# A change to a kernel

A Trainium2 kernel in Tile. Each change is traced through the code before it is run; then its result is given, and at the end why.

## The inputs

From the reference program:

~~~python
D_MODEL = 1024
BATCH = 1
SEQ = 256
DEPTH = 1
HG_HEADS = 4
HG_KDIM = 128
HG_VDIM = 128
HG_KWIDTH = HG_HEADS * HG_KDIM
HG_WIDTH = HG_HEADS * HG_VDIM
DA_HEADS = 4
DA_HEAD_DIM = 64
DA_WIDTH = DA_HEADS * 2 * DA_HEAD_DIM
MIX_WIDTH = HG_WIDTH + DA_WIDTH
IN_SIZES = (HG_KWIDTH, HG_KWIDTH, HG_WIDTH, HG_WIDTH, DA_WIDTH, DA_WIDTH, DA_WIDTH)
IN_WIDTH = sum(IN_SIZES)
D_FF = -(-8 * D_MODEL // (3 * 256)) * 256
CHUNK = 64
Q_BLOCK = 128
EPS = 1e-6
N_MOD = 6
GLA_HEADS = 4
GLA_DK = 128
GLA_DV = 256
GLA_QK = GLA_HEADS * GLA_DK
GLA_V = GLA_HEADS * GLA_DV
GLA_GATE_RANK = 16
GLA_GATE_TEMP = 16.0
RET_HEADS = 4
RET_DK = 256
RET_DV = 512
RET_QK = RET_HEADS * RET_DK
RET_V = RET_HEADS * RET_DV
ROPE_BASE = 10000.0
IN_SPLITS = (GLA_QK, GLA_QK, GLA_V, GLA_V, GLA_GATE_RANK, RET_QK, RET_QK, RET_V, RET_V, D_MODEL, D_MODEL)
D_IN = sum(IN_SPLITS)
N_GROUPS = 4
EXPERTS_PER_GROUP = 8
N_EXPERTS = N_GROUPS * EXPERTS_PER_GROUP
TOP_K_IN_GROUP = 2
EXPERT_HIDDEN = 512
def setup_inputs(seed=0):
    out = dict(first_inputs(seed))
    for name, value in second_inputs(seed + 1).items():
        if name != "x":
            out[name + "_2"] = value
    return out
def setup_inputs(seed=0):
    import zlib
    import numpy as np
    out = dict(_drawn_inputs(seed))
    spreads = {}
    factors = {'hgrn_gnorm_w': 3.169,
     'diff_lambda_k1': 5.668,
     'diff_lambda_q2': 5.68,
     'diff_subln_w': 7.13,
     'norm2_w': 5.772,
     'gla_norm_w_2': 11.398,
     'ret_norm_w_2': 11.847,
     'router_group_b_2': 9.086,
     'norm_ffn_w_2': 3.438,
     'router_expert_b_2': 8.0}
    for name, (base, spread) in spreads.items():
        noise = np.random.default_rng([zlib.crc32(name.encode()), seed]).standard_normal(out[name].shape)
        drawn = base * np.exp(spread * noise) if base else spread * noise
        out[name] = __import__('jax').numpy.asarray(drawn.astype(out[name].dtype))
    for name, factor in factors.items():
        out[name] = (out[name] * factor).astype(out[name].dtype)
    return out
~~~

## The kernel

This version passes the check below. Parts that the changes do not touch are left out, as marked.

~~~python
from contextlib import ExitStack
import concourse.bass as bass
import concourse.tile as tile
from concourse import mybir
from concourse._compat import with_exitstack
F32 = mybir.dt.float32
F32R = mybir.dt.float32r
I32 = mybir.dt.int32
AF = mybir.ActivationFunctionType
ALU = mybir.AluOpType
AX = mybir.AxisListType
PSUM = bass.MemoryType.PSUM
EPS = 1e-6
D = 1024
T = 256
DFF = 2816
LEVELS = (32, 16, 8, 4, 2, 1, 0)
NE = 32
# ... lines 19 to 24 stand in the diff
C_IOTA = C_TRI + 128
C_REV = C_IOTA + 64
# ... lines 27 to 33 stand in the diff
    c = np.zeros((128, C_N), np.float32)
    i = np.arange(128)
    c[:, C_ID:C_ID + 128] = np.eye(128)
    s, t = i[:, None], i[None, :]
    for n, m in enumerate(LEVELS):
        if m:
            k = (s // (2 * m) == t // (2 * m)) & (s % (2 * m) < m)
# ... lines 41 to 49 stand in the diff
        c[:, C_DECAY + 256 * h:C_DECAY + 256 * (h + 1)] = np.where(rel >= 0, np.exp(lg * np.maximum(rel, 0)) / 16.0, 0.0)
    c[:, C_TRI:C_TRI + 128] = s < t
    c[:, C_IOTA:C_IOTA + 64] = np.arange(64)
    c[:, C_REV:C_REV + 4] = 4 - np.arange(4)
    c[:, C_REV + 4:C_REV + 36] = 32 - np.arange(32)
    f = np.float32
    c[:, C_THETA] = f(1.0) / (f(10000.0) ** np.linspace(0.0, 1.0, 128, dtype=f))
# ... lines 57 to 63 stand in the diff
class Net:
    def __init__(self, ctx, tc, t, out, cap=64, dbg=None):
        self.tc, self.nc, self.t, self.out, self.cap = tc, tc.nc, t, out, cap
        self.dbg = dbg or {}
        ent = ctx.enter_context
        self.const = ent(tc.tile_pool(name="const", bufs=1))
        self.small = ent(tc.tile_pool(name="small", bufs=1))
        self.ps = ent(tc.tile_pool(name="ps", bufs=8, space=PSUM))
        self.st = ent(tc.tile_pool(name="st", bufs=NST))
# ... lines 73 to 75 left out
    def psum(self):
        return self.ps.tile([128, 512], F32, name="acc")[:, :]
    def w4(self, dt=F32, n=1024):
        return self.p4.tile([128, n], dt, name="w4", tag="w4")[:, :]
    def w2(self, dt=F32, n=512):
        return self.p2.tile([128, n], dt, name="w2", tag="w2")[:, :]
    def sm(self, n=4):
        assert n <= 16
        t = self.small.tile([128, 16], F32, name="sm", tag="sm", bufs=24)
        return t[:, :n]
# ... lines 86 to 90 left out
    def split_w(self, src, shape):
        nc = self.nc
        n = shape[0] * shape[1] * (shape[2] if len(shape) > 2 else 1)
        h = self.ph.tile([128, 2048], F32R, name="wh", tag="wh")
        l = self.ph.tile([128, 2048], F32R, name="wl", tag="wl")
# ... lines 96 to 99 left out
        hv, lv = h[:, :n].rearrange(pat, **kw), l[:, :n].rearrange(pat, **kw)
# ... lines 101 to 115 left out
        for _ in range(n):
# ... lines 117 to 121 left out
    def drain(self, g=None):
        while self.bg if g is None else g in self.bg:
            self.pump()
    def unit_b(self, st, x, c0, nk, outs, first, last, rot=False):
        nc = self.nc
        if rot:
            h, l = self.split_w(st.rearrange("p c (e two) -> p c two e", two=2), (nk, 2, 128))
        else:
            h, l = self.split_w(st, (nk, 256))
        for f, o in enumerate(outs):
            for c in range(nk):
                ws = slice(c * 256 + f * 128, c * 256 + (f + 1) * 128)
                nc.tensor.matmul(o, h[:, ws], x.h[c0 + c], start=first and c == 0, stop=False)
                nc.tensor.matmul(o, h[:, ws], x.l[c0 + c], start=False, stop=False)
                nc.tensor.matmul(o, l[:, ws], x.h[c0 + c], start=False, stop=last and c == nk - 1)
    def load_b(self, w, col):
        return self.load(w[:, col:col + 256].rearrange("(c p) n -> p c n", p=128), 8, 256)
    def proj_b(self, w, col, ncol, x, cb, rot=False, rate=1):
        for u in range(ncol // 256):
            st = self.load_b(w, col + 256 * u)
            p = self.psum()
# ... lines 143 to 168 stand in the diff
            for j in range(2):
                c = c0 + j
                for t in ts:
                    xh, xl = x.h[c][:, t * 128:(t + 1) * 128], x.l[c][:, t * 128:(t + 1) * 128]
                    s = [slice(j * 1024 + q * 512, j * 1024 + (q + 1) * 512) for q in range(2)]
                    for q in qs:
                        nc.tensor.matmul(p[t][q], xh, h[:, s[q]], start=c == 0, stop=False)
                        nc.tensor.matmul(p[t][q], xh, l[:, s[q]], start=False, stop=False)
                    for q in qs:
                        nc.tensor.matmul(p[t][q], xl, h[:, s[q]], start=False, stop=c == nk - 1)
        held = []
        for g in range(0, nk, 2):
            st = self.load(w[g * 128:(g + 2) * 128, :].rearrange("(c p) n -> p c n", p=128), 2, 1024)
            h, l = self.split_w(st, (2, 1024))
            if g + 4 >= nk:
                held.append((g, h, l))
# ... lines 185 to 190 stand in the diff
                    block(c0, h, l, (t,), (q,))
                cb(t, q, p[t][q])
    def rstd(self, ss, n, w):
        nc = self.nc
        v, r = self.sm(w), self.sm(w)
        nc.vector.tensor_scalar(v, ss, 1.0 / n, EPS, op0=ALU.mult, op1=ALU.add)
        nc.gpsimd.tensor_tensor(r, v, self.neghalf[:, :w], op=ALU.pow)
        return r
    def square_sum(self, h, junk):
        ss = self.sm(2)
        for q in range(2):
            s = slice(q * 512, (q + 1) * 512)
            self.nc.scalar.activation(junk[:, s], h[:, s], AF.Square, accum_out=ss[:, q:q + 1])
        return ss
    def mean_eps(self, ss, mul=None):
        nc = self.nc
        v = self.sm(1)
# ... lines 208 to 210 left out
        nc.vector.tensor_scalar(v, v, 1.0 / D, EPS, op0=ALU.mult, op1=ALU.add)
# ... lines 212 to 236 left out
    def norm_cols(self, ps, scale, shift=None, x=None, c0=0, c1=8):
        nc = self.nc
        x = x or self.new_xt(8)
        for c in range(c0, c1, 2):
            p = ps[c // 2]
            u = self.w2() if shift is not None else None
            for i in range(2):
                k = c + i
                pi = p[:, i * 256:(i + 1) * 256]
                if shift is None:
                    nc.scalar.activation(x.h[k], pi, AF.Copy, scale=scale(k))
                    nc.vector.scalar_tensor_tensor(x.l[k], pi, scale(k), x.h[k].bitcast(F32), op0=ALU.mult, op1=ALU.subtract)
                else:
                    ui = u[:, i * 256:(i + 1) * 256]
                    nc.scalar.activation(x.h[k], pi, AF.Identity, scale=scale(k), bias=shift(k))
                    nc.vector.tensor_scalar(ui, pi, scale(k), shift(k), op0=ALU.mult, op1=ALU.add)
                    nc.vector.tensor_sub(x.l[k], ui, x.h[k].bitcast(F32))
        return x
    def bcast_row(self, ap, n, dt=F32):
        return bass.AP(tensor=ap.tensor, offset=ap.offset, ap=[[0, 128], [1, n]])
    def setup(self):
# ... lines 258 to 287 stand in the diff
        self.neghalf = self.const.tile([128, 16], F32, name="neghalf")
        nc.vector.memset(self.neghalf, -0.5)
# ... lines 290 to 304 stand in the diff
        nc.scalar.activation(s, self.c("c", 0, 8), AF.Silu)
        self.spad = self.const.tile([128, 8, 32], F32, name="spad")
        nc.vector.memset(self.spad, 0.0)
        nc.vector.tensor_copy(self.spad[:, :, 0:1], s[:, :, None])
        self.modc = self.const.tile([128, 4, 8], F32, name="modc")
        self.a1 = self.const.tile([128, 8], F32, name="a1")
        self.modn = {}
    def gate_tile(self, part):
        g = self.w4()
        a = self.t["b_ada"]
        self.nc.sync.dma_start(g, bass.AP(tensor=a.tensor, offset=a.offset + part * 1024, ap=[[0, 128], [1, 1024]]))
        self.modn[part] = g
    def ada01(self, half):
        nc, t = self.nc, self.t
        ms = []
        for part in (1, 0):
            c0 = part * 1024 + half * 512
            p = self.psum()
            for k in range(2):
                st = self.load(t["w_ada"][0, k * 512:(k + 1) * 512, c0:c0 + 512].rearrange("(c p) n -> p c n", p=128), 4, 512)
                for j in range(4):
                    nc.tensor.matmul(p[32 * j:32 * (j + 1), :], self.spad[:, 4 * k + j, :], st[:, j, :],
                                     start=k == 0, stop=k == 1, tile_position=(0, 32 * j))
            m = self.w2()
            nc.scalar.activation(m, p, AF.Copy)
            ms.append((part, m))
        yield
        q = self.psum()
# ... lines 333 to 338 stand in the diff
                nc.vector.scalar_tensor_tensor(self.a1[:, s], self.modc[:, 1, s], 1.0, self.c("norm1_w", half * 4, 4), op0=ALU.add, op1=ALU.mult)
        yield
    def ada(self, part):
        nc, t = self.nc, self.t
        col = {0: 0, 1: 1, 3: 2, 4: 3}
        if part in (2, 5):
            self.gate_tile(part)
        late = None
        for half in range(2):
            c0 = part * 1024 + half * 512
            hs = slice(half * 512, (half + 1) * 512)
            p = self.psum()
            for k in range(2):
                st = self.load(t["w_ada"][0, k * 512:(k + 1) * 512, c0:c0 + 512].rearrange("(c p) n -> p c n", p=128), 4, 512)
                for j in range(4):
                    nc.tensor.matmul(p[32 * j:32 * (j + 1), :], self.spad[:, 4 * k + j, :], st[:, j, :],
                                     start=k == 0, stop=k == 1, tile_position=(0, 32 * j))
            m = self.w2()
            nc.scalar.activation(m, p, AF.Copy)
            yield
            def finish(m=m, hs=hs, half=half):
                q = self.psum()
                if part in (2, 5):
                    g = self.modn[part]
                    nc.tensor.matmul(q, self.ones, m, start=True, stop=True)
                    nc.vector.tensor_add(g[:, hs], g[:, hs], q)
                else:
# ... lines 366 to 372 stand in the diff
        late()
    def decay_scores(self, q, k, b, es, out):
        nc = self.nc
        f = lambda a, n: a.rearrange("p (b i) -> p b i", i=n)
        at = [self.w2() for _ in range(2)]
        out += at
        for a in at:
            nc.gpsimd.memset(a, 0.0)
        gk, gq = self.w4(), self.w4()
        b64 = f(b, 64)
        nc.vector.tensor_sub(f(gk, 64), b64, b64[:, :, 63:64].to_broadcast([128, 16, 64]))
        nc.scalar.activation(gk, gk, AF.Exp, scale=-es)
        nc.scalar.activation(gq, b, AF.Exp, scale=es)
        eb = self.sm(16)
        nc.scalar.activation(eb, b64[:, :, 63], AF.Exp, scale=es)
        nc.vector.tensor_mul(gk, gk, k)
        yield
        nc.vector.tensor_mul(gq, gq, q)
        sx = self.w2()
        g3 = lambda a, h, c: a[:, h * 256 + c * 64:h * 256 + (c + 1) * 64]
        for h in range(4):
            nc.vector.tensor_scalar(sx[:, h * 64:(h + 1) * 64], g3(gk, h, 0), eb[:, h * 4 + 1:h * 4 + 2], None, op0=ALU.mult)
# ... lines 395 to 426 left out
        for n, m in enumerate(LEVELS):
            nxt = factors(LEVELS[n + 1]) if n + 1 < len(LEVELS) else None
# ... lines 429 to 431 left out
            for i in range(2):
                if p is None or not m:
                    p = self.psum()
                for h in range(4):
                    o = i * 256 + h * 64 if m else h * 128
                    for half in range(2):
# ... lines 438 to 444 left out
                        nc.tensor.matmul(p[half * 64:(half + 1) * 64, o:o + w], left, right, start=True, stop=True,
                                         tile_position=(0, 64 * half))
# ... lines 447 to 466 left out
    def gated(self, ps, nh, gate):
        nc = self.nc
        per = nh // len(ps)
        dv = 512 // per
        ss = self.sm(nh)
        for b, p in enumerate(ps):
            sq = self.w2()
            nc.scalar.activation(sq, p, AF.Square)
            nc.vector.tensor_reduce(ss[:, b * per:(b + 1) * per], sq.rearrange("p (h v) -> p h v", h=per), axis=AX.X, op=ALU.add)
        r = self.rstd(ss, dv, nh)
        ys = []
        for b, p in enumerate(ps):
            y = self.w2()
            if gate is None:
                nc.vector.tensor_mul(y.rearrange("p (h v) -> p h v", h=per), p.rearrange("p (h v) -> p h v", h=per),
                                     r[:, b * per:(b + 1) * per, None].to_broadcast([128, per, dv]))
            else:
                for h in range(per):
                    s = slice(h * dv, (h + 1) * dv)
                    nc.vector.scalar_tensor_tensor(y[:, s], p[:, s], r[:, b * per + h:b * per + h + 1], gate(b)[:, s],
                                                   op0=ALU.mult, op1=ALU.mult)
            ys.append(y)
        return ys
    def to_xt(self, y, w, dst, c0, i):
        nc = self.nc
        n = w.shape[1]
        p = self.psum()
        for j in range(4):
            nc.tensor.transpose(p[:, j * 128:(j + 1) * 128], y[:, j * 128:(j + 1) * 128], self.ident)
        v = lambda a: a.rearrange("p (c t) -> p c t", c=4)
        hi, lo = [v(a)[:, :, i * 128:(i + 1) * 128] for a in (dst.h4[c0 // 4], dst.l4[c0 // 4])]
        if n <= 2:
            for j in range(n):
                e = slice(j, 4, n)
                nc.scalar.activation(hi[:, e, :], v(p)[:, e, :], AF.Copy, scale=w[:, j:j + 1])
                nc.vector.scalar_tensor_tensor(lo[:, e, :], v(p)[:, e, :], w[:, j:j + 1], hi[:, e, :].bitcast(F32),
                                               op0=ALU.mult, op1=ALU.subtract)
        else:
# ... lines 505 to 513 stand in the diff
            x.l4.append(l)
            for j in range(4):
                x.add(h[:, j * 256:(j + 1) * 256], l[:, j * 256:(j + 1) * 256])
        return x
# ... lines 518 to 536 stand in the diff
        def on_f(i, p):
            s = slice(i * 512, (i + 1) * 512)
            nc.scalar.activation(f[:, s], p, AF.Sigmoid)
            for j in range(2):
                hd = 2 * i + j
                s = slice(hd * 256, (hd + 1) * 256)
                nc.vector.tensor_scalar(f[:, s], f[:, s], olb[:, hd:hd + 1], lb[:, hd:hd + 1], op0=ALU.mult, op1=ALU.add)
# ... lines 544 to 563 stand in the diff
        for half in range(2):
            for _ in cols:
                break
# ... lines 567 to 580 stand in the diff
                    if not n:
                        nc.scalar.activation(f, f, AF.Ln)
                        b = self.cumsum(f)
# ... lines 584 to 597 stand in the diff
                for hd in range(4):
                    self.apply_scores(res[:2], res[2], i, hd, o[:, hd * 128:(hd + 1) * 128],
                                      lambda tt, hd=hd: v[:, tt * 512 + hd * 128:tt * 512 + (hd + 1) * 128])
                os.append(o)
# ... lines 602 to 614 stand in the diff
        nc.vector.tensor_reduce(lm[:, 0:2], lv[:, 0:2, :], axis=AX.X, op=ALU.add)
        nc.scalar.activation(lm[:, 2:4], lm[:, 0:2], AF.Exp)
        nc.vector.tensor_sub(lm[:, 4:5], lm[:, 3:4], lm[:, 2:3])
        nc.vector.tensor_scalar(lm[:, 5:6], lm[:, 4:5], 0.2, None, op0=ALU.subtract)
        nlam = self.const.tile([128, 1], F32, name="nlam")
        p = self.psum()
        nc.tensor.matmul(p[:, 0:1], self.ones[0:1, :], lm[:, 5:6], start=True, stop=True)
        nc.vector.tensor_copy(nlam, p[:, 0:1])
# ... lines 623 to 687 stand in the diff
                y = self.w2()
# ... lines 689 to 695 stand in the diff
        nc.vector.scalar_tensor_tensor(a2, self.modc[:, 3, :], 1.0, self.c("norm2_w", 0, 8), op0=ALU.add, op1=ALU.mult)
        g2 = self.ada(5)
        next(g2)
        tr = self.norm_tr(self.norm_rows(h))
        u = self.norm_cols(tr, lambda k_: a2[:, k_:k_ + 1], lambda k_: self.modc[:, 2, k_:k_ + 1])
        self.bg.append(g2)
        ff = XT()
        for g0 in range(0, DFF, 256):
            n = 256
            sg = []
            def on_g(i, p):
                s = self.w2()
                nc.scalar.activation(s, p, AF.Silu)
                sg.append(s)
            def on_u(i, p):
                s = sg[i]
                nc.vector.tensor_mul(s, s, p)
                x = self.w4(F32R)
                self.split_x(x[:, :512], x[:, 512:], s)
                for j in range(2):
                    ff.add(x[:, j * 256:(j + 1) * 256], x[:, 512 + j * 256:512 + (j + 1) * 256])
            self.proj_b(t["w_ffn_gate"][0], g0, n, u, on_g)
# ... lines 718 to 726 left out
        for i in range(2):
# ... lines 728 to 735 left out
            r2 = self.inv_sqrt(self.mean_eps(s2, rr))
# ... lines 737 to 771 left out
    def second(self):
# ... lines 773 to 783 left out
        wh, wl = self.split_w(st, (8, 128))
# ... lines 785 to 793 left out
        for i in range(2):
            p = self.psum()
            z, e = self.w2(), self.w2()
            for j in range(2):
                hd = 2 * i + j
# ... lines 799 to 809 left out
        res, ot = [], []
        def gla():
# ... lines 812 to 816 left out
            for i in range(2):
                os = [self.psum(), self.psum()]
                for hd in range(4):
                    self.apply_scores(res[:2], res[2], i, hd, os[hd // 2][:, (hd % 2) * 256:(hd % 2 + 1) * 256],
                                      lambda tt, hd=hd: v[tt][:, hd * 256:(hd + 1) * 256])
                ys = self.gated(os, 4, lambda b_, i=i: gg[i][:, b_ * 512:(b_ + 1) * 512])
# ... lines 823 to 836 left out
        for base in (3088, 4112):
            tiles = [self.w4(), self.w4()]
# ... lines 839 to 857 left out
        self.drain()
        self.proj_b(t["w_branch_gla_2"][0], 0, 1024, ot[0], mul_ma)
        rv, rg, rt = [], [], self.new_xt4(16)
# ... lines 861 to 872 left out
        def retention():
            a = scores(0)
            yield
            for hd in range(4):
                while len(rg) <= hd:
                    yield
                ys = []
# ... lines 880 to 900 left out
        for hd in range(4):
# ... lines 902 to 910 left out
        self.drain()
# ... lines 912 to 928 left out
    def route(self):
        nc, t = self.nc, self.t
        h = self.h
        const, mo = self.const, self.mo
# ... lines 933 to 982 left out
        V.tensor_tensor(ge, gl, gm.to_broadcast([128, 2, 4]), op=ALU.subtract)
        nc.scalar.activation(ge, ge, AF.Exp)
        V.tensor_reduce(gs, ge, axis=AX.X, op=ALU.add)
# ... lines 986 to 999 left out
        e, w1, w2 = tl(1), tl(1), tl(1)
# ... lines 1001 to 1038 left out
        for half in range(2):
# ... lines 1040 to 1047 left out
    def experts(self):
# ... lines 1049 to 1054 left out
        NR = 4
        for rd in range(NE // NR):
            e0 = rd * NR
# ... lines 1058 to 1074 left out
            for pr in range(NR // 2):
# ... lines 1076 to 1078 left out
                for wname, o in (("expert_w_gate_2", gp), ("expert_w_up_2", up)):
                    ws = [self.load_e(t[wname], e, 8) for e in es]
# ... lines 1081 to 1089 left out
                h4 = hid.rearrange("s (p c) -> s c p", c=4)
# ... lines 1091 to 1094 left out
                ws = [self.load_e(t["expert_w_down_2"], e, 4) for e in es]
# ... lines 1096 to 1117 left out
    def overflow(self):
# ... lines 1119 to 1121 left out
        with tc.If(n > self.cap):
            with tc.tile_pool(name="ov", bufs=1) as ov:
# ... lines 1124 to 1132 left out
                with tc.For_i(0, NE, 1) as e:
# ... lines 1134 to 1145 left out
                    for f in range(4):
                        pg, pu = self.psum(), self.psum()
                        for p, name in ((pg, "expert_w_gate_2"), (pu, "expert_w_up_2")):
                            for c in range(8):
                                w4 = w[name][c // 4].rearrange("p (c m f) -> p c f m", c=4, f=4)
# ... lines 1151 to 1161 left out
    def finish(self):
# ... lines 1163 to 1165 left out
        for i in range(2):
            o = self.tmp.tile([128, 1024], F32, name="fo", tag="t4", bufs=3)
            r = self.row_rstd(self.h[i], o)
            nc.vector.scalar_tensor_tensor(o, self.h[i], r, fw, op0=ALU.mult, op1=ALU.mult)
            (nc.sync, nc.scalar)[i].dma_start(self.out[0, i * 128:(i + 1) * 128, :], o)
    def run(self):
        tc, nc, t = self.tc, self.nc, self.t
        self.h = [self.const.tile([128, 1024], F32, name=f"h{i}") for i in range(2)]
        with tc.tile_pool(name="ph", bufs=3, reuse_waits="tile") as ph, \
                tc.tile_pool(name="p4", bufs=16, reuse_waits="tile") as p4, \
                tc.tile_pool(name="p2", bufs=9, reuse_waits="tile") as p2:
            self.ph, self.p4, self.p2 = ph, p4, p2
            self.bg = []
            self.setup()
            self.ada_setup()
            cols = self.ada01(0)
            next(cols)
            ps = self.norm_tr(self.norm_rows(self.h))
            tr = [self.w2() for _ in ps]
            for i, p in enumerate(ps):
# ... lines 1186 to 1192 stand in the diff
                tc.tile_pool(name="mo", bufs=1, reuse_waits="tile") as mo, \
                tc.tile_pool(name="tmp", bufs=2, reuse_waits="tile") as tmp:
            self.st2, self.mo, self.tmp = st2, mo, tmp
            self.route()
            self.experts()
            self.overflow()
            self.finish()
_INS = ["x", "c", "w_ada", "b_ada", "norm1_w", "w_in", "hgrn_lb_logits", "hgrn_gnorm_w", "diff_lambda_q1",
        "diff_lambda_k1", "diff_lambda_q2", "diff_lambda_k2", "diff_subln_w", "w_out", "norm2_w", "w_ffn_gate",
        "w_ffn_up", "w_ffn_down", "final_norm_w", "positions_2", "norm_mix_w_2", "w_in_2", "gla_gk_up_2",
        "gla_gk_bias_2", "gla_norm_w_2", "w_branch_gla_2", "ret_norm_w_2", "w_branch_ret_2", "w_out_2",
# ... lines 1204 to 1206 left out
def kernel_body(ctx: ExitStack, tc: tile.TileContext, t: dict, out: bass.AP, **kw):
# ... lines 1208 to 1225 left out
~~~

## The check

Each version is built for the chip and then run in the instruction-level simulator with its race detector on. The run must end, and the outputs must be finite and agree with the reference within bounds. A version can fail by a data race, a semaphore race, a deadlock, NaN or inf, wrong values, a read of memory that it has not written, or a refusal by the build. The simulator fills memory that was never written with NaN and refuses most reads of bytes that still belong to an earlier tile. Tile gives a tile its slot at its first write; tiles of one tag take their slots in the order in which the code first writes them, while other ready work may be reordered; a deadlock over slots is found when the kernel is built.

## Change 1, to the kernel above

~~~diff
--- before.py
+++ after.py
@@ -19,6 +19,7 @@
 HID = 512
 NST = 7
 NST2 = 8
+R0, R1, R2, R3, R4 = 2, 2, 2, 2, 2
 C_ID = 0
 C_MASK = 128
 C_TRI = C_MASK + 64 * 6 + 128
@@ -27,7 +28,7 @@
 C_THETA = C_REV + 36
 C_RES = C_THETA + 4
 C_DIST = C_RES
-C_DECAY = C_DIST + 512
+C_DECAY = C_DIST + 1536
 C_N = C_DECAY + 1024
 def _constants():
     import numpy as np
@@ -41,9 +42,13 @@
             c[:, C_MASK + 64 * n:C_MASK + 64 * (n + 1)] = k[:, i % (2 * m) >= m]
         else:
             c[:, C_MASK + 64 * n:C_MASK + 64 * n + 128] = s == t
-    for b in range(2):
-        q, k = i[:, None] + 128 * b, np.arange(256)[None, :]
-        c[:, C_DIST + 256 * b:C_DIST + 256 * (b + 1)] = np.where(k <= q, (k - q).astype(np.float32), -1e30)
+    o = C_DIST
+    for b, heads in enumerate(((0, 1, 2, 3), (0, 1, 2, 3))):
+        for hd in heads:
+            n = 128 * (b + 1)
+            q, k = i[:, None] + 128 * b, np.arange(n)[None, :]
+            c[:, o:o + n] = np.where(k <= q, 2.0 ** (-2.0 * (hd + 1)) * (k - q), -1e30)
+            o += n
     for h in range(4):
         lg = np.log(1.0 - 2.0 ** (-5.0 - h))
         rel = np.arange(256)[None, :] - i[:, None]
@@ -57,7 +62,7 @@
     return c
 class XT:
     def __init__(self):
-        self.h, self.l = [], []
+        self.h, self.l, self.h4, self.l4 = [], [], [], []
     def add(self, h, l):
         self.h.append(h)
         self.l.append(l)
@@ -143,26 +148,29 @@
             self.unit_b(st, x, 0, 8, (p[:, :256], p[:, 256:]), True, True, rot)
             cb(u, p)
             self.pump(rate)
+    def cols_a(self, p, h, l, x, c0):
+        nc = self.nc
+        for j in range(4):
+            c = c0 + j
+            hs, ls = h[:, j * 512:(j + 1) * 512], l[:, j * 512:(j + 1) * 512]
+            for t in range(2):
+                xh, xl = x.h[c][:, t * 128:(t + 1) * 128], x.l[c][:, t * 128:(t + 1) * 128]
+                nc.tensor.matmul(p[t], xh, hs, start=c == 0, stop=False)
+                nc.tensor.matmul(p[t], xh, ls, start=False, stop=False)
+                nc.tensor.matmul(p[t], xl, hs, start=False, stop=c == 7)
     def proj_a(self, w, col, x, cb, rate=1):
         nc = self.nc
         p = [self.psum(), self.psum()]
         for u in range(2):
             st = self.load(w[u * 512:(u + 1) * 512, col:col + 512].rearrange("(c p) n -> p c n", p=128), 4, 512)
             h, l = self.split_w(st, (4, 512))
-            for j in range(4):
-                c = u * 4 + j
-                hs, ls = h[:, j * 512:(j + 1) * 512], l[:, j * 512:(j + 1) * 512]
-                for t in range(2):
-                    xh, xl = x.h[c][:, t * 128:(t + 1) * 128], x.l[c][:, t * 128:(t + 1) * 128]
-                    nc.tensor.matmul(p[t], xh, hs, start=c == 0, stop=False)
-                    nc.tensor.matmul(p[t], xh, ls, start=False, stop=False)
-                    nc.tensor.matmul(p[t], xl, hs, start=False, stop=c == 7)
+            self.cols_a(p, h, l, x, u * 4)
             if not u:
                 self.pump(rate)
         for t in range(2):
             cb(t, p[t])
         self.pump(rate)
-    def rows_a(self, w, nk, x, cb, rate=0):
+    def rows_a(self, w, nk, x, cb, rate=0, before=None):
         nc = self.nc
         p = [[self.psum() for _ in range(2)] for _ in range(2)]
         def block(c0, h, l, ts, qs):
@@ -185,6 +193,7 @@
             else:
                 block(g, h, l, (0, 1), (0, 1))
                 self.pump(rate)
+        before and before()
         for t in range(2):
             for q in range(2):
                 for c0, h, l in held:
@@ -258,30 +267,11 @@
         nc, t = self.nc, self.t
         cst = self.const.tile([128, C_RES], F32, name="cst")
         self.cst = cst
+        self.cols, self.col = self.const.tile([128, 96], F32, name="cols"), {}
         nc.scalar.dma_start(cst[:, :128], t["cst"][:, :128])
-        groups = [[("c", 0, 8), ("norm1_w", 0, 8), ("b_ada", 0, 16)],
-                  [("b_ada", 3072, 16), ("norm2_w", 0, 8), ("hgrn_lb_logits", 0, 8), ("hgrn_gnorm_w", 0, 1),
-                   ("diff_subln_w", 0, 1), ("norm_mix_w_2", 0, 8), ("gla_gk_bias_2", 0, 4), ("gla_norm_w_2", 0, 2),
-                   ("ret_norm_w_2", 0, 16)]]
-        self.col, tiles, n = {}, [], 0
-        for gi, rows in enumerate(groups):
-            rt, r0 = self.w2()[:, :128], 0
-            for name, o, r in rows:
-                a = t[name]
-                nc.scalar.dma_start(rt[r0:r0 + r, :], bass.AP(tensor=a.tensor, offset=a.offset + o, ap=[[128, r], [1, 128]]))
-                self.col.setdefault(name, n + r0 if name != "b_ada" or not gi else None)
-                r0 += r
-            if gi:
-                self.col["b_ada2"] = n
-            tiles.append((rt, n, r0))
-            n += r0
-            if not gi:
-                for i in range(2):
-                    nc.scalar.dma_start(self.h[i], t["x"][0, i * 128:(i + 1) * 128, :])
-        self.lv = self.const.tile([1, 4, 64], F32, name="lv")
-        for i, m in enumerate(("diff_lambda_q1", "diff_lambda_q2", "diff_lambda_k1", "diff_lambda_k2")):
-            nc.scalar.dma_start(self.lv[:, i, :], t[m])
-        nc.scalar.dma_start(cst[:, 128:], t["cst"][:, 128:C_RES])
+        early = self.load_rows(nc.scalar, [("c", 0, 8), ("norm1_w", 0, 8), ("b_ada", 0, 16)])
+        for i in range(2):
+            nc.scalar.dma_start(self.h[i], t["x"][0, i * 128:(i + 1) * 128, :])
         self.ident = cst[:, C_ID:C_ID + 128]
         self.ones = self.const.tile([128, 128], F32, name="ones")
         nc.vector.memset(self.ones, 1.0)
@@ -290,15 +280,35 @@
         self.scanm = self.const.tile([128, 1024], F32, name="scanm")
         nc.gpsimd.memset(self.scanm, 1.0)
         nc.gpsimd.memset(self.scanm.rearrange("p (b i) -> p b i", i=64)[:, :, 0:1], 0.0)
-        self.cols = self.const.tile([128, n], F32, name="cols")
-        def columns(rt, o, r):
-            p = self.psum()
-            nc.tensor.transpose(p[:, :r], rt[:r, :], self.ident[:r, :r])
-            nc.vector.tensor_copy(self.cols[:, o:o + r], p[:, :r])
-        columns(*tiles[0])
-        self.late_columns = lambda: columns(*tiles[1])
+        self.columns(early)
+    def load_rows(self, eng, rows):
+        rt, r0, c0 = self.w2()[:, :128], 0, sum(r for r, _ in self.col.values())
+        for name, o, r in rows:
+            a = self.t[name]
+            eng.dma_start(rt[r0:r0 + r, :], bass.AP(tensor=a.tensor, offset=a.offset + o, ap=[[128, r], [1, 128]]))
+            self.col[name + str(o) if o else name] = (r, c0 + r0)
+            r0 += r
+        return rt, c0, r0
+    def columns(self, rows):
+        nc = self.nc
+        rt, c0, r = rows
+        p = self.psum()
+        nc.tensor.transpose(p[:, :r], rt[:r, :], self.ident[:r, :r])
+        nc.vector.tensor_copy(self.cols[:, c0:c0 + r], p[:, :r])
+    def late_setup(self):
+        nc, t = self.nc, self.t
+        rows = self.load_rows(nc.sync, [
+            ("b_ada", 3072, 16), ("norm2_w", 0, 8), ("hgrn_lb_logits", 0, 8), ("hgrn_gnorm_w", 0, 1),
+            ("diff_subln_w", 0, 1), ("norm_mix_w_2", 0, 8), ("gla_gk_bias_2", 0, 4), ("gla_norm_w_2", 0, 2),
+            ("ret_norm_w_2", 0, 16)])
+        self.lv = self.const.tile([1, 4, 64], F32, name="lv")
+        for i, m in enumerate(("diff_lambda_q1", "diff_lambda_q2", "diff_lambda_k1", "diff_lambda_k2")):
+            nc.sync.dma_start(self.lv[:, i, :], t[m])
+        nc.sync.dma_start(self.cst[:, 128:], t["cst"][:, 128:C_RES])
+        return rows
     def c(self, name, i=0, n=1):
-        return self.cols[:, self.col[name] + i:self.col[name] + i + n]
+        c0 = self.col[name][1] + i
+        return self.cols[:, c0:c0 + n]
     def ada_setup(self):
         nc = self.nc
         s = self.sm(8)
@@ -333,6 +343,7 @@
         for part, m in ms:
             for i in range(4):
                 nc.tensor.matmul(q[:, part * 4 + i:part * 4 + i + 1], m[:, i * 128:(i + 1) * 128], self.ones[:, 0:1], start=True, stop=True)
+        for part, m in ms:
             s = slice(half * 4, (half + 1) * 4)
             nc.vector.tensor_add(self.modc[:, part, s], q[:, part * 4:part * 4 + 4], self.c("b_ada", part * 8 + half * 4, 4))
             if part:
@@ -366,7 +377,7 @@
                     for i in range(4):
                         nc.tensor.matmul(q[:, i:i + 1], m[:, i * 128:(i + 1) * 128], self.ones[:, 0:1], start=True, stop=True)
                     nc.vector.tensor_add(self.modc[:, col[part], half * 4:(half + 1) * 4], q[:, :4],
-                                         self.c("b_ada2", (col[part] - 2) * 8 + half * 4, 4))
+                                         self.c("b_ada3072", (col[part] - 2) * 8 + half * 4, 4))
             if late:
                 late()
             late = finish
@@ -505,9 +516,8 @@
             u = v(self.w2())
             nc.vector.tensor_mul(u, v(p), w[:, :, None].to_broadcast([128, 4, 128]))
             self.split_x(hi, lo, u)
-    def new_xt4(self, nch):
-        x = XT()
-        x.h4, x.l4 = [], []
+    def new_xt4(self, nch, x=None):
+        x = x or XT()
         for i in range(0, nch, 4):
             h, l = self.w4(F32R), self.w4(F32R)
             x.h4.append(h)
@@ -518,19 +528,20 @@
     def first(self):
         nc, t = self.nc, self.t
         tc = self.tc
-        l0, l1 = self.c("hgrn_lb_logits", 0, 4), self.c("hgrn_lb_logits", 4, 4)
-        mx, e0, e1 = self.sm(4), self.sm(4), self.sm(4)
         lb = self.const.tile([128, 4], F32, name="lb")
         olb = self.const.tile([128, 4], F32, name="olb")
-        nc.vector.tensor_max(mx, l0, l1)
-        nc.vector.tensor_sub(e0, l0, mx)
-        nc.vector.tensor_sub(e1, l1, mx)
-        nc.scalar.activation(e0, e0, AF.Exp)
-        nc.scalar.activation(e1, e1, AF.Exp)
-        nc.vector.tensor_add(e1, e1, e0)
-        nc.vector.reciprocal(e1, e1)
-        nc.vector.tensor_mul(lb, e0, e1)
-        nc.vector.tensor_scalar(olb, lb, -1.0, 1.0, op0=ALU.mult, op1=ALU.add)
+        def lower_bounds():
+            l0, l1 = self.c("hgrn_lb_logits", 0, 4), self.c("hgrn_lb_logits", 4, 4)
+            mx, e0, e1 = self.sm(4), self.sm(4), self.sm(4)
+            nc.vector.tensor_max(mx, l0, l1)
+            nc.vector.tensor_sub(e0, l0, mx)
+            nc.vector.tensor_sub(e1, l1, mx)
+            nc.scalar.activation(e0, e0, AF.Exp)
+            nc.scalar.activation(e1, e1, AF.Exp)
+            nc.vector.tensor_add(e1, e1, e0)
+            nc.vector.reciprocal(e1, e1)
+            nc.vector.tensor_mul(lb, e0, e1)
+            nc.vector.tensor_scalar(olb, lb, -1.0, 1.0, op0=ALU.mult, op1=ALU.add)
         h = self.h
         w = t["w_in"][0]
         q, k, f = self.w4(), self.w4(), self.w4()
@@ -544,20 +555,15 @@
             s = slice(i * 512, (i + 1) * 512)
             nc.vector.tensor_scalar(k[:, s], f[:, s], -1.0, 1.0, op0=ALU.mult, op1=ALU.add)
         def keep(dst, scale=1.0):
-            def cb(i, p):
-                if scale == 1.0:
-                    nc.vector.tensor_copy(dst[:, i * 512:(i + 1) * 512], p)
-                else:
-                    nc.vector.tensor_scalar(dst[:, i * 512:(i + 1) * 512], p, scale, None, op0=ALU.mult)
-            return cb
-        aq, ak, av = self.w4(), self.w4(), self.w4()
+            return lambda i, p: nc.scalar.activation(dst[:, i * 512:(i + 1) * 512], p, AF.Copy, scale=scale)
+        v, g = self.w4(), self.w4()
         u = self.new_xt(8)
-        cbs = ((512, on_f), (0, keep(q)), (2048, keep(aq, 0.125)))
+        cbs = ((512, on_f), (0, keep(q)), (1024, keep(v)))
         acc = [[self.psum(), self.psum()] for _ in cbs]
         tr, cols = self.tr
         zero = self.w2(F32R)
         nc.vector.memset(zero.bitcast(F32), 0.0)
-        for p in acc:
+        for p in acc[:2]:
             for i in range(2):
                 nc.tensor.matmul(p[i], zero[:, :128], zero, start=True, stop=False)
         del p
@@ -567,14 +573,19 @@
             self.norm_cols(tr, lambda k_: self.a1[:, k_:k_ + 1], lambda k_: self.modc[:, 0, k_:k_ + 1], u, 4 * half, 4 * half + 4)
             for n, (col, cb) in enumerate(cbs):
                 st = self.load(w[half * 512:(half + 1) * 512, col:col + 512].rearrange("(c p) n -> p c n", p=128), 4, 512)
+                if n == 1 and not half:
+                    rows = self.late_setup()
                 wh, wl = self.split_w(st, (4, 512))
-                for f_ in range(4):
-                    o = acc[n][f_ // 2][:, (f_ % 2) * 256:(f_ % 2 + 1) * 256]
-                    for c in range(4):
-                        ws, kc = slice(c * 512 + f_ * 128, c * 512 + (f_ + 1) * 128), half * 4 + c
-                        nc.tensor.matmul(o, wh[:, ws], u.h[kc], start=False, stop=False)
-                        nc.tensor.matmul(o, wh[:, ws], u.l[kc], start=False, stop=False)
-                        nc.tensor.matmul(o, wl[:, ws], u.h[kc], start=False, stop=kc == 7 and f_ % 2 == 1)
+                if n == 2:
+                    self.cols_a(acc[n], wh, wl, u, 4 * half)
+                else:
+                    for f_ in range(4):
+                        o = acc[n][f_ // 2][:, (f_ % 2) * 256:(f_ % 2 + 1) * 256]
+                        for c in range(4):
+                            ws, kc = slice(c * 512 + f_ * 128, c * 512 + (f_ + 1) * 128), half * 4 + c
+                            nc.tensor.matmul(o, wh[:, ws], u.h[kc], start=False, stop=False)
+                            nc.tensor.matmul(o, wh[:, ws], u.l[kc], start=False, stop=False)
+                            nc.tensor.matmul(o, wl[:, ws], u.h[kc], start=False, stop=kc == 7 and f_ % 2 == 1)
                 if half:
                     for i in range(2):
                         cb(i, acc[n][i])
@@ -584,14 +595,13 @@
                 elif n == 1:
                     cols = self.ada01(1)
                     next(cols)
+                    self.columns(rows)
+                    lower_bounds()
         del acc
-        res = []
-        v, g, mix = self.w4(), self.w4(), []
+        res, mixt = [], XT()
         def hgrn():
             yield from self.decay_scores(q, k, b, 1.0, res)
-            while not mix:
-                yield
-            mx_ = mix[0]
+            self.new_xt4(4, mixt)
             os = []
             for i in range(2):
                 o = self.psum()
@@ -602,13 +612,14 @@
             ys = [self.gated([os[i]], 4, lambda b_, i=i: g[:, i * 512:(i + 1) * 512])[0] for i in range(2)]
             yield
             for i in range(2):
-                self.to_xt(ys[i], self.c("hgrn_gnorm_w"), mx_, 0, i)
-            yield
-        self.bg.append(hgrn())
-        dist_t = self.w2()
-        nc.sync.dma_start(dist_t, t["cst"][:, C_DIST:C_DIST + 512])
+                self.to_xt(ys[i], self.c("hgrn_gnorm_w"), mixt, 0, i)
+        hg = hgrn()
+        self.bg.append(hg)
         self.bg.append(self.ada(2))
-        self.proj_b(w, 2560, 512, u, keep(ak), rate=2)
+        self.proj_a(w, 1536, u, lambda i, p: nc.scalar.activation(g[:, i * 512:(i + 1) * 512], p, AF.Silu), rate=R0)
+        aq, ak, av = self.w4(), self.w4(), self.w4()
+        self.proj_b(w, 2048, 512, u, keep(aq, 0.125), rate=R1)
+        self.proj_b(w, 2560, 512, u, keep(ak), rate=R2)
         lv = self.lv
         lm = self.const.tile([1, 8], F32, name="lm")
         nc.vector.tensor_mul(lv[:, 0:2, :], lv[:, 0:2, :], lv[:, 2:4, :])
@@ -623,65 +634,71 @@
         sub = self.const.tile([128, 1], F32, name="sub")
         nc.vector.tensor_scalar(sub, self.c("diff_subln_w"), 0.8, None, op0=ALU.mult)
         wts = [self.w2(), self.w4()]
+        got_v, groups = [], []
         def attention():
-            def weights(i, hd):
+            def weights(i, heads):
                 n = 128 * (i + 1)
-                slope = 2.0 ** (-2.0 * (hd + 1))
-                s = self.w2()
-                s3 = s.rearrange("p (m k) -> p m k", m=2)[:, :, :n]
+                s = self.w4()
+                s4 = s.rearrange("p (m h k) -> p m h k", m=2, k=n)
+                nh = len(heads)
+                dist = self.w2()
+                o = C_DIST + 512 * len(groups)
+                groups.append(i)
+                nc.sync.dma_start(dist, t["cst"][:, o:o + 512])
                 for m in range(2):
                     p = self.psum()
-                    r = slice(m * 64, (m + 1) * 64)
-                    nc.tensor.matmul(p[:, :n], aq[r, hd * 256 + i * 128:hd * 256 + (i + 1) * 128],
-                                     ak[r, hd * 256:hd * 256 + n], start=True, stop=True, tile_position=(64 * m, 0))
-                    nc.vector.scalar_tensor_tensor(s3[:, m, :], dist_t[:, 256 * i:256 * i + n], slope, p[:, :n],
+                    for j, hd in enumerate(heads):
+                        r = slice(m * 64, (m + 1) * 64)
+                        nc.tensor.matmul(p[:, j * n:(j + 1) * n], aq[r, hd * 256 + i * 128:hd * 256 + (i + 1) * 128],
+                                         ak[r, hd * 256:hd * 256 + n], start=True, stop=True, tile_position=(64 * m, 0))
+                    nc.vector.tensor_add(s[:, m * 512:(m + 1) * 512], dist, p)
+                mx, sm = self.sm(2 * nh), self.sm(2 * nh)
+                s3 = s.rearrange("p (g k) -> p g k", k=n)
+                nc.vector.tensor_reduce(mx, s3, axis=AX.X, op=ALU.max, negate=True)
+                for j in range(2 * nh):
+                    nc.scalar.activation(s3[:, j, :], s3[:, j, :], AF.Exp, bias=mx[:, j:j + 1], accum_out=sm[:, j:j + 1])
+                r = self.sm(2 * nh)
+                nc.vector.reciprocal(r, sm)
+                nc.vector.tensor_scalar(r[:, nh:], r[:, nh:], nlam, None, op0=ALU.mult)
+                for j in range(nh):
+                    nc.scalar.activation(s4[:, 1, j, :], s4[:, 1, j, :], AF.Copy, scale=r[:, nh + j:nh + j + 1])
+                    nc.vector.scalar_tensor_tensor(s4[:, 0, j, :], s4[:, 0, j, :], r[:, j:j + 1], s4[:, 1, j, :],
                                                    op0=ALU.mult, op1=ALU.add)
-                mx, sm = self.sm(2), self.sm(2)
-                nc.vector.tensor_reduce(mx, s3, axis=AX.X, op=ALU.max, negate=True)
-                for m in range(2):
-                    nc.scalar.activation(s3[:, m, :], s3[:, m, :], AF.Exp, bias=mx[:, m:m + 1], accum_out=sm[:, m:m + 1])
-                r = self.sm(2)
-                nc.vector.reciprocal(r, sm)
-                nc.vector.tensor_mul(r[:, 1:2], r[:, 1:2], nlam)
-                nc.scalar.activation(s3[:, 1, :], s3[:, 1, :], AF.Copy, scale=r[:, 1:2])
-                nc.vector.scalar_tensor_tensor(s3[:, 0, :], s3[:, 0, :], r[:, 0:1], s3[:, 1, :], op0=ALU.mult, op1=ALU.add)
-                return s
-            todo = [(i, hd) for i in range(2) for hd in range(4)]
+                return s4
+            todo = [(0, (0, 1, 2, 3)), (1, (0, 1)), (1, (2, 3))]
             s = weights(*todo[0])
             yield
-            for j, (i, hd) in enumerate(todo):
-                nxt = weights(*todo[j + 1]) if j < 7 else None
-                n = 128 * (i + 1)
+            for n, (i, heads) in enumerate(todo):
+                nxt = weights(*todo[n + 1]) if n < 2 else None
                 pt = self.psum()
-                for kt in range(i + 1):
-                    nc.tensor.transpose(pt[:, kt * 128:(kt + 1) * 128], s[:, kt * 128:(kt + 1) * 128], self.ident)
-                nc.scalar.activation(wts[i][:, hd * n:hd * n + n], pt[:, :n], AF.Copy)
+                for j in range(4):
+                    hj, kt = j // (i + 1), j % (i + 1)
+                    nc.tensor.transpose(pt[:, j * 128:(j + 1) * 128], s[:, 0, hj, kt * 128:(kt + 1) * 128], self.ident)
+                o = wts[i][:, (n - 1) * 512:n * 512] if i else wts[0]
+                nc.scalar.activation(o, pt, AF.Copy)
                 s = nxt
                 yield
+            while not got_v:
+                yield
+            self.new_xt4(4, mixt)
+            ays = []
+            for i in range(2):
+                o = self.psum()
+                for hd in range(4):
+                    for kt in range(i + 1):
+                        nc.tensor.matmul(o[:, hd * 128:(hd + 1) * 128], wts[i][:, (hd * (i + 1) + kt) * 128:(hd * (i + 1) + kt + 1) * 128],
+                                         av[:, kt * 512 + hd * 128:kt * 512 + (hd + 1) * 128], start=kt == 0, stop=kt == i)
+                ays.append(self.gated([o], 4, None)[0])
+            yield
+            for i in range(2):
+                self.to_xt(ays[i], sub, mixt, 4, i)
         att = attention()
         self.bg.append(att)
-        self.proj_a(w, 1024, u, lambda i, p: nc.scalar.activation(v[:, i * 512:(i + 1) * 512], p, AF.Copy), rate=2)
+        self.proj_a(w, 3072, u, keep(av), rate=R3)
+        got_v.append(1)
+        self.drain(hg)
         self.bg.append(self.ada(3))
-        self.proj_a(w, 1536, u, lambda i, p: nc.scalar.activation(g[:, i * 512:(i + 1) * 512], p, AF.Silu), rate=3)
         self.bg.append(self.ada(4))
-        mix.append(self.new_xt4(8))
-        mixt = mix[0]
-        self.proj_a(w, 3072, u, lambda i, p: nc.scalar.activation(av[:, i * 512:(i + 1) * 512], p, AF.Copy), rate=4)
-        self.drain()
-        os = []
-        for i in range(2):
-            o = self.psum()
-            for hd in range(4):
-                for kt in range(i + 1):
-                    nc.tensor.matmul(o[:, hd * 128:(hd + 1) * 128], wts[i][:, (hd * (i + 1) + kt) * 128:(hd * (i + 1) + kt + 1) * 128],
-                                     av[:, kt * 512 + hd * 128:kt * 512 + (hd + 1) * 128], start=kt == 0, stop=kt == i)
-            os.append(o)
-        ays = [self.gated([o], 4, None)[0] for o in os]
-        def att_t():
-            for i in range(2):
-                self.to_xt(ays[i], sub, mixt, 4, i)
-            yield
-        self.bg.append(att_t())
         def add_gated(part):
             def cb(i, q_, p):
                 s = slice(q_ * 512, (q_ + 1) * 512)
@@ -689,7 +706,7 @@
                 nc.vector.tensor_mul(y, p, self.modn[part][:, s])
                 nc.vector.tensor_add(h[i][:, s], h[i][:, s], y)
             return cb
-        self.rows_a(t["w_out"][0], 8, mixt, add_gated(2), rate=1)
+        self.rows_a(t["w_out"][0], 8, mixt, add_gated(2), rate=R4, before=lambda: self.drain(att))
         self.drain()
         self.dump("h1", h[0])
         a2 = self.const.tile([128, 8], F32, name="a2")
@@ -1186,7 +1203,6 @@
                 (nc.vector.tensor_copy if i % 2 else nc.scalar.copy)(tr[i], p)
             del ps
             self.tr = tr, cols
-            self.late_columns()
             self.first()
             self.second()
         with tc.tile_pool(name="st2", bufs=NST2, reuse_waits="tile") as st2, \
~~~

### Trace

1. The diff in order.
   - `R0`..`R4` are added, all 2. `C_DECAY` moves by 1024, and `_constants` writes per-head sloped distances at `C_DIST`.
   - `XT` gains `h4, l4`.
   - `cols_a` is split out of `proj_a`, and `rows_a` gains `before`.
   - `setup` is split into `load_rows`, `columns` and `late_setup`. `self.col` now holds pairs, and "b_ada2" becomes "b_ada3072".
   - `ada01` gets two loops over `ms`. `new_xt4` takes an `x`.
   - In `first`: `lower_bounds` is deferred, the third accumulated projection becomes column 1024 (`v`), and `mixt` is filled by `hgrn` and `attention`.
   - Attention weights come in three groups using tag w4, and the value product moves into the generator.
   - `run` drops `late_columns`.

2. Constants. For b=0, n=128 and four heads take 512 columns. For b=1, n=256 and four heads take 1024. The sum is 1536, equal to the gap `C_DIST + 1536`. The reader uses `o = C_DIST + 512 * len(groups)`: trip 0 at offset 0 (i=0, heads 0-3), trip 1 at 512 (i=1, heads 0,1), trip 2 at 1024 (i=1, heads 2,3). Calls come in `todo` order, so each slice matches. The slope is now inside the table and the score is only added, which agrees with the old `scalar_tensor_tensor`. `C_RES` is unchanged, so `cst` does not grow.

3. Columns. Early rows: 8+8+16=32. Late rows: 16+8+8+1+1+8+4+2+16=64. The total is 96, the width of `cols`. `c0` sums the counts before the loop adds to them: 0, then 32. The row at offset 3072 has 16*128 values, parts 3 and 4, and `(col[part] - 2) * 8` gives 0 and 8. Every printed `self.c` name has an entry.

4. Is any late column or constant read before it is written? `late_setup` is called at half 0, n 1. `self.columns(rows)` and `lower_bounds()` stand under `elif n == 1`, whose partner is `if half`, so they run at half 0, n 1. The first reader of `lb`, `on_f`, runs at half 1. `cst[:, 128:]` is loaded before `hgrn` starts. What comes earlier needs `ident`, the first 128 columns, which has its own earlier DMA. `lv` is read after the `ak` projection. These close.

5. PSUM start bits. Zero matmuls now cover only `acc[:2]`. The skill page on PSUM states that a starting matmul clears bits over the whole bank and overwrites, while later ones add where the bit is set. `cols_a` writes the full 512 columns of `p[t]` with `start=c == 0`. On half 0, c=0 starts each of the two banks; on half 1, c=4..7 add; stop falls at c=7. The two tokens' tiles are separate banks. `v` then has the layout `[token, t*512 + hd*128]` that `apply_scores` slices. Closed.

6. `ada01`: eight single-column starts into bank `q` now precede both reads. Each start clears bits, not data, and no column accumulates twice, so splitting the loops leaves the values intact.

7. Bank count. `acc[2]` is first written at n=2 of half 0. Before that, 4 banks plus ada and column temporaries are in use; afterwards 6, plus `q` makes 7 of 8. Later, `proj_a` holds 2 and `rows_a` holds 4, with generators adding a few that are evacuated within a step (`os`, two at most). This stays within 8.

8. Attention shapes. `s` is w4 [128,1024]. For i=0, n=128, h=4; for i=1, n=256, h=2, so m*h*k=1024 both times. `p` is filled over nh*n=512 columns, and `dist` is w2 with 512. Row tiles 0 and 64 use different `p` tiles, as the skill page on PSUM requires for one bank. `mx`, `sm` and `r` have at most 8 columns, below 16. Index j = m*nh+h, so `r[:, nh:]` is map 1, scaled by `nlam`. Transposes: for i=1, j=0..3 gives (0,0),(0,1),(1,0),(1,1). The outputs `wts[1][:, (n-1)*512:n*512]` land at 0 and 512, matching `(hd*2+kt)*128`. For i=0, `wts[0]` is hd*128. All correct. `nlam` as a scalar operand is a [128,1] fp32 value per partition, which the VectorE page allows.

9. Does `mixt` exist when used? `to_xt` indexes `dst.h4[c0 // 4]`: 0 for `hgrn`, 1 for `attention`. If `attention` reached `to_xt` while `hgrn` had not yet appended, the index would fail. `attention` needs six resumptions: one for the first weights, three in the loop, one for the product, one for `to_xt`. The body of `pump` is left out. Under rotation, before `att` joins there are 4+4+4=12 pump steps. `ada(2)` takes 2 (two yields), which leaves `hgrn` 10. In `proj_a(3072)` each gets 2, then `drain(hg)` alternates, so `hgrn` has about 15 turns when `attention` has six. `decay_scores` prints one yield and has seven levels; part of it is left out. On the printed lines the margin is ample. Since the index is positional, a swapped append order would also be harmless.

10. `rows_a` with nk=8: g=0 and 2 use chunks 0..3, complete after `drain(hg)`. g=4 and 6 are held, and `before and before()` drains `att` ahead of their blocks, so `x.h[4..7]` exist and are written. Held pairs take 2 of 3 `ph` slots. `modn[2]` is finished before `add_gated`, since `ada(2)` ended early.

11. Could tag w4 (16 slots) deadlock? When `att` starts: u 4, `modn` 1, q,k,b 3, v,g 2, aq,ak 2, first `s` 1 make 13, less q,k,b once `decay_scores` ends. Its factor tiles are partly left out. By turn 9 or so of `hgrn` that work is near its end, so q, k, b leave before `nxt`, `wts[1]`, `av` and the `mixt` pairs arrive: 4+1+2+2+2+1+1+2=15. Attention's own `mixt` pair comes after `s` and `nxt` go. Tag w2: `at` 2, `res[2]`, `wts[0]`, `dist`, m, and `sq`/`y` temporaries stay within 9; the persistent `dist_t` is gone.

12. In `first`'s loop, live w2 tiles at half 0, n 1 are two `tr`, `rows` and two `m`, 5 of 9.

13. Weighing: no printed line gives a fault. The riskiest new access is the read of `mixt` chunks 4..7 in the held blocks, closed by `before=lambda: self.drain(att)`. The main residual is w4 slot pressure through the left-out part of `decay_scores`. The forecast is a pass.

Verdict before the run: it passes the check (chance of passing: 80 in 100).

### Result

The version passed the check.

## Why change 1 passed

A near version failed with a data race:

~~~text
PsumBankConflict: PSUM bank conflict (core 0): PE WRITE(acc_1212) and the earlier PE WRITE(acc_1212) both use PSUM bank 5, partitions 0-31, and nothing orders them: the earlier instruction is PE instruction #730 and engine PE is only synchronized with PE instructions through #672. PSUM collision: two Tensor Engine matmuls from different row tiles (stationary operands at SBUF partitions 0 and 64, tiling mode 64x128) write the same PSUM bank quadrant (partitions 0-127 and 0-127) without ordering. The PE array runs different row tiles of one tiling mode concurrently; on trn2 this is NRT error 1004 (PSUM_COLLISION) at 4 or more fp32 columns per matmul and silently wrong sums at 1-2 columns.
[cut]
~~~

From that version to this one (the hunks that bear on the fault; 5 others are left out):

~~~diff
--- before.py
+++ after.py
@@ -633,23 +635,22 @@
         nc.vector.tensor_scalar(sub, self.c("diff_subln_w"), 0.8, None, op0=ALU.mult)
         wts = [self.w2(), self.w4()]
-        got_v = []
+        got_v, groups = [], []
         def attention():
             def weights(i, heads):
                 n = 128 * (i + 1)
                 s = self.w4()
-                s4 = s.rearrange("p (h m k) -> p h m k", m=2, k=n)
+                s4 = s.rearrange("p (m h k) -> p m h k", m=2, k=n)
                 nh = len(heads)
-                for j0 in range(0, nh, 2 - i):
+                dist = self.w2()
+                o = C_DIST + 512 * len(groups)
+                groups.append(i)
+                nc.sync.dma_start(dist, t["cst"][:, o:o + 512])
+                for m in range(2):
                     p = self.psum()
-                    for j in range(j0, j0 + 2 - i):
-                        hd = heads[j]
-                        pj = p[:, (j - j0) * 256:(j - j0) * 256 + 2 * n]
-                        for m in range(2):
-                            r = slice(m * 64, (m + 1) * 64)
-                            nc.tensor.matmul(pj[:, m * n:(m + 1) * n], aq[r, hd * 256 + i * 128:hd * 256 + (i + 1) * 128],
-                                             ak[r, hd * 256:hd * 256 + n], start=True, stop=True, tile_position=(64 * m, 0))
-                        nc.vector.scalar_tensor_tensor(
-                            s4[:, j, :, :], dist_t[:, None, 256 * i:256 * i + n].to_broadcast([128, 2, n]), 2.0 ** (-2.0 * (hd + 1)),
-                            pj.rearrange("p (m k) -> p m k", m=2), op0=ALU.mult, op1=ALU.add)
+                    for j, hd in enumerate(heads):
+                        r = slice(m * 64, (m + 1) * 64)
+                        nc.tensor.matmul(p[:, j * n:(j + 1) * n], aq[r, hd * 256 + i * 128:hd * 256 + (i + 1) * 128],
+                                         ak[r, hd * 256:hd * 256 + n], start=True, stop=True, tile_position=(64 * m, 0))
+                    nc.vector.tensor_add(s[:, m * 512:(m + 1) * 512], dist, p)
                 mx, sm = self.sm(2 * nh), self.sm(2 * nh)
                 s3 = s.rearrange("p (g k) -> p g k", k=n)
~~~

The riskiest place is the score matmuls in `weights`. They contract over 64 rows starting at `r = slice(m * 64, (m + 1) * 64)`, with `tile_position=(64 * m, 0)`, so m=0 and m=1 are different row tiles of the PE array.

The rule comes from the message and agrees with the Trainium skill's PSUM page: different row tiles may not write one bank at the same time, and software must order them.

Here `p = self.psum()` stands inside `for m in range(2):`. One tile therefore takes only one row tile's matmuls: 4 × 128 columns for i=0, 2 × 256 for i=1. Two live tiles never share a bank, and a reused slot waits for the `tensor_add` that read it.

The near version took `p` per `j0` and ran m inside it, writing `pj[:, m * n:(m + 1) * n]`. Both row tiles then wrote disjoint columns of one bank with no wait between them. The message says the same: two PE writes to acc_1212 in bank 5, stationary operands at partitions 0 and 64, mode 64x128. It names no source line, so that pair is likely this one.

The m-major layout `"p (m h k) -> p m h k"` and the per-head table let one `tensor_add` drain each m. No chip run of the near version is shown; the PSUM page measured error 1004 for such writes at 4 or more columns.

The trace in hindsight. Step 8 decided it: "Row tiles 0 and 64 use different `p` tiles", which is exactly what separates this version from the failing one. Step 12 counts loosely: `norm_cols` indexes `ps[c // 2]` up to 3, so there are four `tr` tiles, of which two are still to be read at that point, and `zero` also has tag w2; with all of them the count is 8 of 9. Recounted and right: 512+1024=1536 table columns, 32+64=96 column rows, eight starts in `ada01`, six resumptions of `attention`, 12 pump steps before `att` joins. Steps 7, 9 and 11 rest partly on left-out lines (`pump`, parts of `decay_scores`, `apply_scores`); the pass settles for the build and the simulator that w4 slots do not deadlock and that `mixt` has both pairs in time. Step 13 names the held `mixt` read as riskiest; the near failure shows that the row-tile banks were the closer edge.

To carry over. When a change regroups small-K matmuls with `tile_position` rows 0 and 64 into shared PSUM tiles, check that each PSUM tile receives only one row tile, since disjoint columns of one bank do not keep two row tiles apart.
